# A change to a kernel

A Trainium2 kernel in raw Bass. Each change is traced through the code before it is run; then its result is given, and at the end why.

## The inputs

From the reference program:

~~~python
D_MODEL = 1024
BATCH = 1
SEQ = 512
DEPTH = 1
DEC_BATCH = 8
DEC_SEQ = 8
PAST_LEN = 2048
PAGE_SIZE = 128
H_A = 8
DH_A = D_MODEL // 16
A_W = H_A * DH_A
MOBA_BLOCK = 256
MOBA_TOPK = 3
MOBA_Q_CHUNK = 64
ROT_DIMS = DH_A // 4
ROPE_THETA = 500000.0
H_M = 4
DH_M = D_MODEL // 8
M_W = H_M * DH_M
MLSTM_CHUNK = 128
FORGET_BIAS_LO = 3.0
FORGET_BIAS_HI = 6.0
D_FF = 4 * D_MODEL
RMS_EPS = 1e-6
SPLIT_SIZES = (A_W, A_W, A_W, M_W, M_W, M_W, M_W, H_M, H_M, D_MODEL, D_MODEL)
D_IN = sum(SPLIT_SIZES)
kernel_name = 'moba_mlstm_gated_hybrid_step'
_drawn_inputs = setup_inputs
def setup_inputs(seed: int = 0) -> dict:
    key = jax.random.key(seed)
    ks = jax.random.split(key, 24)
    n_pages = PAST_LEN // PAGE_SIZE
    n_pool = (DEC_BATCH * n_pages * 5) // 4
    nrm = jax.random.normal
    f32 = jnp.float32
    x_prompt = nrm(ks[0], (BATCH, SEQ, D_MODEL), f32)
    x_sample = nrm(ks[1], (DEC_BATCH, DEC_SEQ, D_MODEL), f32)
    cache_k = nrm(ks[2], (n_pool, PAGE_SIZE, H_A, DH_A), f32)
    cache_v = nrm(ks[3], (n_pool, PAGE_SIZE, H_A, DH_A), f32)
    state_C = 0.3 * nrm(ks[4], (DEC_BATCH, H_M, DH_M, DH_M), f32)
    state_n = 0.3 * nrm(ks[5], (DEC_BATCH, H_M, DH_M), f32)
    state_m = nrm(ks[6], (DEC_BATCH, H_M), f32)
    page_table = jax.random.permutation(ks[7], n_pool)[:DEC_BATCH * n_pages].reshape(DEC_BATCH, n_pages).astype(jnp.int32)
    g_pre_mix = 1.0 + 0.05 * nrm(ks[8], (D_MODEL,), f32)
    w_in = nrm(ks[9], (D_MODEL, D_IN), f32) * D_MODEL ** -0.5
    b_if = jnp.concatenate([0.1 * nrm(ks[10], (H_M,), f32),
                            jnp.linspace(FORGET_BIAS_LO, FORGET_BIAS_HI, H_M, dtype=f32) + 0.1 * nrm(ks[11], (H_M,), f32)])
    w_attn_br = nrm(ks[12], (A_W, D_MODEL), f32) * A_W ** -0.5
    w_mlstm_br = nrm(ks[13], (M_W, D_MODEL), f32) * M_W ** -0.5
    w_out = nrm(ks[14], (D_MODEL, D_MODEL), f32) * D_MODEL ** -0.5
    g_post_mix = 1.0 + 0.05 * nrm(ks[15], (D_MODEL,), f32)
    g_pre_mlp = 1.0 + 0.05 * nrm(ks[16], (D_MODEL,), f32)
    w_up = nrm(ks[17], (D_MODEL, D_FF), f32) * D_MODEL ** -0.5
    w_down = nrm(ks[18], (D_FF, D_MODEL), f32) * D_FF ** -0.5
    g_post_mlp = 1.0 + 0.05 * nrm(ks[19], (D_MODEL,), f32)
    return {'x_prompt': x_prompt, 'x_sample': x_sample, 'cache_k': cache_k, 'cache_v': cache_v,
            'state_C': state_C, 'state_n': state_n, 'state_m': state_m, 'page_table': page_table,
            'g_pre_mix': g_pre_mix, 'w_in': w_in, 'b_if': b_if, 'w_attn_br': w_attn_br,
            'w_mlstm_br': w_mlstm_br, 'w_out': w_out, 'g_post_mix': g_post_mix, 'g_pre_mlp': g_pre_mlp,
            'w_up': w_up, 'w_down': w_down, 'g_post_mlp': g_post_mlp}
def setup_inputs(seed=0):
    import zlib
    import numpy as np
    out = dict(_drawn_inputs(seed))
    spreads = {}
    factors = {}
    for name, (base, spread) in spreads.items():
        noise = np.random.default_rng([zlib.crc32(name.encode()), seed]).standard_normal(out[name].shape)
        drawn = base * np.exp(spread * noise) if base else spread * noise
        out[name] = __import__('jax').numpy.asarray(drawn.astype(out[name].dtype))
    for name, factor in factors.items():
        out[name] = (out[name] * factor).astype(out[name].dtype)
    return out
~~~

## The kernel

This version passes the check below. Parts that the changes do not touch are left out, as marked.

~~~python
from contextlib import ExitStack, contextmanager
import concourse.bass as bass
from concourse import mybir
ALU = mybir.AluOpType
ACT = mybir.ActivationFunctionType
F32 = mybir.dt.float32
F32R = mybir.dt.float32r
I32 = mybir.dt.int32
X = mybir.AxisListType.X
NEG = -1.0e30
P = 128
D = 1024
KT = D // P
T = 512
PT = T // P
B, S = 8, 8
NS = B * S
NT = T + NS
HALFT = NT // 2
TILES = PT + 1
HA, DH = 8, 64
HP = HA // 2
HM, DM = 4, 128
# ... lines 24 to 26 left out
HALF = DH // 8
FF = 4096
EPS = 1e-6
CH = 512
QA, KA, VA, QM, KM, VM, OM = (CH * j for j in range(7))
IF0 = 7 * CH
GA0 = IF0 + 2 * HM
NSLOT = 4
AHEAD = 3
SC = DH ** -0.5
RING = 8
class Count:
    def __init__(self):
        self.base = self.n = self.per = 0
# ... lines 41 to 47 left out
class Counts:
    def __init__(self, eng):
        self.eng, self.of = eng, {}
# ... lines 51 to 53 left out
    def loop(self, times, per):
        with self.eng.Fori(0, times) as i:
            for name, k in per.items():
                c = self[name]
                c.base, c.n, c.per, c.i = c.base + c.n, 0, k, i
            yield i
            for name, k in per.items():
                c = self[name]
                assert c.n == k, (name, c.n, k)
                c.base, c.n, c.per, c.i = c.base + k * times, 0, 0, None
class Order:
    def __init__(self, eng, sem, count):
        self.eng, self.sem, self.count = eng, sem, count
# ... lines 67 to 75 left out
):
# ... lines 77 to 80 left out
    R4 = R3 + 2 * KT * NT * 4
    RW = R4 + TILES * D * 4
# ... lines 83 to 85 left out
    def sb(name, shape, dt=F32, region=None, offset=None):
        size = 4
        for s in shape[1:]:
            size *= s
        where = at[region] if offset is None else offset
        if offset is None:
            at[region] = (where + size + 31) // 32 * 32
            assert at[region] <= tops[region], (name, at[region], tops[region])
        return nc.alloc_sbuf_tensor_at(name, shape, dt, offset=where)
    def pair(name, shape, region):
        return sb(name + "_hi", shape, F32R, region), sb(name + "_lo", shape, F32R, region)
    hT = pair("hT", [P, KT, NT], "R1")
# ... lines 98 to 101 left out
    h2T = pair("h2T", [P, KT, NT], "R1")
    tok = sb("tok", [P, TILES, 7 * CH], F32, "R2")
    at["R2"] = R2
    uT = pair("uT", [P, KT, NT], "R2")
    u32 = sb("u32", [P, KT, NT], F32, offset=at["R2"])
    wide = sb("wide", [P, TILES, D], F32, "R2")
    xn = sb("xn", [P, TILES, D], F32, offset=R2 + 2 * KT * NT * 4)
    hole = [R2 + t * 7 * CH * 4 for t in range(PT)]
    sg = sb("sg", [P, 2 * KT * NT], F32, "R3")
    at["R3"] = R3
    hid = pair("hid", [P, KT, NT], "R3")
    x = sb("x", [P, TILES, D], F32, "R4")
    at["R4"] = R4
    qc = sb("qc", [P, PT, P], F32, "R4")
    kc = sb("kc", [P, PT, P], F32, "R4")
    vc = sb("vc", [P, PT, P], F32, "R4")
    QTp = sb("QTp", [P, T], F32, "R4")
    KTp = sb("KTp", [P, T], F32, "R4")
    pr = sb("pr", [P, 3, T], F32, "R4")
    prT = sb("prT", [P, 2, PT * P], F32, "R4")
    at["R4"] = R4
    mq = sb("mq", [P, HM, P], F32, "R4")
    mk = sb("mk", [P, HM, P], F32, "R4")
    mv = sb("mv", [P, HM, DM + 1], F32, "R4")
    mqT = sb("mqT", [P, HM, P], F32, "R4")
    mkT = sb("mkT", [P, HM, P], F32, "R4")
    CTn = sb("CTn", [P, HM, DM + 1], F32, "R4")
    gap = sb("gap", [P, HM, P], F32, "R4")
    wgt = sb("wgt", [P, HM, P], F32, "R4")
    mkw = sb("mkw", [P, HM, P], F32, "R4")
    mA = sb("mA", [P, HM, P], F32, offset=hole[0])
    mnum = sb("mnum", [P, HM, DM + 1], F32, offset=hole[0] + 2048)
    mout = sb("mout", [P, HM, DM], F32, offset=hole[1])
    mdg = sb("mdg", [P, HM, P], F32, offset=hole[1] + 2048)
    Cst = sb("Cst", [P, HM, DM], F32, offset=hole[1] + 4096)
    nst = sb("nst", [HM, DM], F32, offset=hole[2])
    at["R4"] = R4
    kring = sb("kring", [P, RING, CH], F32, "R4")
# ... lines 140 to 146 stand in the diff
    sA = sb("sA", [NS, HM, NS], F32, offset=base + 43776)
    sdg = sb("sdg", [NS, HM, NS], F32, offset=base + 44800)
    snum = sb("snum", [NS, HM, DM + 1], F32, offset=base + 45824)
    sout = sb("sout", [NS, HM, DM], F32, offset=base + 47904)
    sv = sb("sv", [NS, HM, DM + 1], F32, offset=base + 49952)
# ... lines 152 to 158 stand in the diff
    sO = sb("sO", [P, P], F32, offset=base + 45056)
    kb = sb("kb", [P, HP, S], F32, offset=base + 45568)
    assert 56128 <= PT * 7 * CH * 4
    w32 = sb("w32", [P, NSLOT, CH], F32, "RW")
    w_hi, w_lo = pair("w", [P, NSLOT, CH], "RW")
    gB = sb("gB", [P, D], F32, "RC")
    junk = sb("junk", [P, D], F32, "RC")
    snn = sb("snn", [B, HM * DM], F32, offset=at["RC"] - 4 * D)
# ... lines 167 to 172 left out
    same = sb("same", [NS, B, S], F32, "RC")
# ... lines 174 to 224 left out
    spowT = sb("spowT", [NS, P], F32, "RC")
# ... lines 226 to 230 left out
    ps = nc.alloc_psum_tensor("ps", [P, 8, CH], F32)
    def sem(name):
        if name not in names:
            names[name] = stack.enter_context(nc.semaphore(name))
        return names[name]
# ... lines 236 to 255 left out
    def w_high(eng, n, width=CH):
        c = n["w_step"]
        j = (c.base + c.n) % NSLOT
        u = n[f"slot{j}"]
        eng.wait_ge(sem(f"w_in{j}"), u.value(16, 16))
        eng.wait_ge(sem(f"w_used{j}"), u.value())
        eng.activation(w_hi[:, j, 0:width], w32[:, j, 0:width], ACT.Copy).then_inc(sem(f"w_high{j}"), 1)
        u.add()
        c.n += 1
    def w_low(eng, n, width=CH):
        c = n["w_step"]
        j = (c.base + c.n) % NSLOT
        u = n[f"slot{j}"]
        eng.wait_ge(sem(f"w_high{j}"), u.value(1, 1))
        eng.tensor_tensor(w_lo[:, j, 0:width], w32[:, j, 0:width], w_hi[:, j, 0:width].bitcast(F32),
                          ALU.subtract).then_inc(sem(f"w_split{j}"), 1)
        u.add()
        c.n += 1
# ... lines 274 to 283 left out
    def banks(*turns):
        free = {f"free{b}": sum(b < t for t in turns) for b in range(max(turns))}
        return free | {f"full{b}": sum(b < t - 1 for t in turns) for b in range(max(turns) - 1)}
    def fill(eng, n, b):
        eng.wait_ge(sem(f"free{b}"), n[f"free{b}"].value())
# ... lines 289 to 292 left out
    def drain(eng, n, b, last=False):
        if last:
            eng.wait_ge(sem(f"w_used{NSLOT - 1}"), n[f"slot{NSLOT - 1}"].value())
# ... lines 296 to 298 left out
    def drained(ins, n, b):
        ins.then_inc(sem(f"free{b}"), 1)
# ... lines 301 to 306 left out
    def tokens_chunk(eng, n, left, kt, ready=None):
# ... lines 308 to 322 left out
    def features_chunk(eng, n, right, kt, nts=4):
# ... lines 324 to 351 left out
    def norm_apply(eng, tag, src, dst):
        for t in range(TILES):
            r = rows(t)
            eng.scalar_tensor_tensor(out=dst[0:r, t, :], in0=src[0:r, t, :], scalar=rinv[0:r, t:t + 1],
                                     in1=gB[0:r, :], op0=ALU.mult, op1=ALU.mult).then_inc(sem("normed"), 1)
# ... lines 357 to 384 left out
    def all_out(eng, n):
        for b in range(8):
            eng.wait_ge(sem(f"free{b}"), n[f"free{b}"].value())
    def constants(eng):
# ... lines 389 to 392 left out
        for buf, v in fills:
            eng.memset(buf[tuple(slice(None) for _ in buf.shape)], v).then_inc(sem("filled"), 1)
# ... lines 395 to 427 left out
    def load_x(eng, tag, after=None):
# ... lines 429 to 433 left out
    def load_g(eng, g, name="g_in"):
        eng.dma_start(gB[:, :], g.rearrange("(a n) -> a n", a=1).broadcast_to([P, D])).then_inc(sem(name), 16)
    ALL8 = steps(8)
    def sp_project(eng, n):
        def w_rows(k, first, width=CH):
            return w_in[k * P:(k + 1) * P, first:first + width]
        with n.loop(7, ALL8) as c:
            for k in range(KT):
                w_load(eng, n, w_in[k * P:(k + 1) * P, bass.ds(c * CH, CH)])
        for k in range(KT):
            w_load(eng, n, w_rows(k, IF0, P))
        with n.loop(4, ALL8) as c:
            for k in range(KT):
                w_load(eng, n, w_in[k * P:(k + 1) * P, bass.ds(c * CH + GA0, CH)])
    def pe_project(eng, n):
        with n.loop(7, ALL8 | banks(TILES)):
            tokens_chunk(eng, n, hT, KT)
        features_chunk(eng, n, hT, KT, 1)
        with n.loop(4, ALL8 | banks(8)):
            features_chunk(eng, n, hT, KT)
# ... lines 454 to 462 left out
    def act_project(eng, n):
        with n.loop(7, ALL8 | banks(TILES)) as c:
            for _ in range(KT):
                w_high(eng, n)
            copy_tokens(eng, n, lambda t: tok[0:rows(t), t, bass.ds(c * CH, CH)], 0)
        for _ in range(KT):
            w_high(eng, n)
        for h in range(2):
            if h == 0:
                eng.wait_ge(sem("small_in"), 64)
            drain(eng, n, h, h == 1)
            drained(eng.activation(gates[:, h * HALFT:(h + 1) * HALFT], ps[0:2 * HM, h, 0:HALFT],
                                   ACT.Identity, bias=bif[:, :]), n, h)
        with n.loop(4, ALL8 | banks(8)) as c:
            for _ in range(KT):
                w_high(eng, n)
            for b in range(8):
                drain(eng, n, b, b == 7)
                dst = sg[:, bass.ds(c * (4 * NT) + (b // 2) * NT + (b % 2) * HALFT, HALFT)]
                drained(eng.activation(dst, ps[:, b, 0:HALFT], ACT.Sigmoid), n, b)
        projected(eng)
        for t, r in ((slice(0, PT), P), (slice(PT, TILES), NS)):
            eng.activation(tok[0:r, t, KM:KM + CH], tok[0:r, t, KM:KM + CH], ACT.Copy,
                           scale=DM ** -0.5).then_inc(sem("km_scaled"), 1)
            eng.activation(tok[0:r, t, OM:OM + CH], tok[0:r, t, OM:OM + CH],
                           ACT.Sigmoid).then_inc(sem("km_scaled"), 1)
    def dve_project(eng, n):
        with n.loop(7, ALL8 | banks(TILES)) as c:
            for _ in range(KT):
                w_low(eng, n)
            copy_tokens(eng, n, lambda t: tok[0:rows(t), t, bass.ds(c * CH, CH)], 1)
        for _ in range(KT):
            w_low(eng, n)
        for h in range(2):
            skip(n, h, h == 1)
        with n.loop(4, ALL8 | banks(8)):
            for _ in range(KT):
                w_low(eng, n)
            for b in range(8):
                skip(n, b, b == 7)
    def projected(eng, n_chunks=7):
        for t in range(TILES):
            eng.wait_ge(sem(f"free{t}"), FREE0[t] + n_chunks)
    FREE0 = [2, 2, 1, 1, 1, 1, 1, 1]
    def pool_rotary(eng):
        projected(eng)
        eng.wait_ge(sem("small_in"), 64)
        order = Order(eng, sem("rotated"), Count())
        for t, nt, r in ((slice(0, PT), PT, P), (slice(PT, TILES), 1, NS)):
            if nt == 1:
                heads = tok[0:r, PT, QA:QA + 2 * CH].rearrange("p (h d) -> p h d", d=DH)
                x1, x2 = heads[:, :, 0:HALF], heads[:, :, HALF:2 * HALF]
                shape = [r, 2 * HA, HALF]
                cos = rot[0:r, PT, 0:HALF].unsqueeze(1).broadcast_to(shape)
                sin = rot[0:r, PT, HALF:2 * HALF].unsqueeze(1).broadcast_to(shape)
                y = [b[0:r, 0, :, :] for b in rt]
            else:
                heads = tok[:, t, QA:QA + 2 * CH].rearrange("p t (h d) -> p t h d", d=DH)
                x1, x2 = heads[:, :, :, 0:HALF], heads[:, :, :, HALF:2 * HALF]
                shape = [r, PT, 2 * HA, HALF]
                cos = rot[0:r, t, 0:HALF].unsqueeze(2).broadcast_to(shape)
                sin = rot[0:r, t, HALF:2 * HALF].unsqueeze(2).broadcast_to(shape)
                y = [b[0:r, :, :, :] for b in rt]
            order(eng.tensor_tensor(y[0], x1, sin, ALU.mult))
            order(eng.tensor_tensor(y[1], x2, sin, ALU.mult))
            order(eng.tensor_tensor(y[2], x1, cos, ALU.mult))
            order(eng.tensor_tensor(y[3], x2, cos, ALU.mult))
            order(eng.tensor_tensor(x1, y[2], y[1], ALU.subtract))
            order(eng.tensor_tensor(x2, y[3], y[0], ALU.add))
        for dst, c in ((k_prompt, KA), (v_prompt, VA)):
            eng.dma_start(dst[0].rearrange("(t p) h d -> p t (h d)", p=P),
                          tok[:, 0:PT, c:c + CH]).then_inc(sem("kv_out"), 16)
        for dst, c in ((k_sample, KA), (v_sample, VA)):
            eng.dma_start(dst.rearrange("b s h d -> (b s) (h d)"),
                          tok[0:NS, PT, c:c + CH]).then_inc(sem("kv_out"), 16)
    ROTATED = 12
    def pool_heads(eng):
        with eng.Fori(0, HP) as i:
            eng.wait_ge(sem("a_turned"), i * 2)
            eng.tensor_copy(qc[:, :, :], tok[:, 0:PT, bass.ds(i * P + QA, P)]).then_inc(sem("a_copied"), 1)
            eng.tensor_copy(kc[:, :, :], tok[:, 0:PT, bass.ds(i * P + KA, P)]).then_inc(sem("a_copied"), 1)
            eng.wait_ge(sem("a_pv"), i * 8)
            eng.tensor_copy(vc[:, :, :], tok[:, 0:PT, bass.ds(i * P + VA, P)]).then_inc(sem("a_copied"), 1)
# ... lines 546 to 592 left out
    def act_prompt(eng):
        with eng.Fori(0, HP) as i:
# ... lines 595 to 611 left out
            eng.activation(attT_flat[0][:, bass.ds(i * NT, T)], ps[:, 7, :], ACT.Copy).then_inc(sem("a_high"), 1)
# ... lines 613 to 649 left out
        for b, c0 in ((0, QA), (1, KA)):
# ... lines 651 to 660 left out
        order(eng.scalar_tensor_tensor(out=lf[:, :, :], in0=f, scalar=-1.0, in1=f, op0=ALU.mult, op1=ALU.min))
# ... lines 662 to 674 left out
    def pool_mlstm(eng):
# ... lines 676 to 678 left out
        eng.memset(mv[:, :, DM:DM + 1], 1.0).then_inc(sem("m_set"), 1)
        eng.memset(CTn[:, :, :], 0.0).then_inc(sem("m_set"), 1)
        eng.memset(mprev[:, :], 0.0).then_inc(sem("m_set"), 1)
        with eng.Fori(0, PT) as c:
            eng.wait_ge(sem("m_update"), c)
            row = lambda c0: tok_flat[:, bass.ds(c * (7 * CH) + c0, CH)].rearrange("p (h d) -> p h d", d=DM)
            eng.tensor_copy(mq[:, :, :], row(QM)).then_inc(sem("m_copied"), 1)
            eng.tensor_copy(mk[:, :, :], row(KM)).then_inc(sem("m_copied"), 1)
            eng.tensor_copy(mv[:, :, 0:DM], row(VM)).then_inc(sem("m_copied"), 1)
# ... lines 688 to 692 left out
    def pe_mlstm(eng):
        eng.wait_ge(sem("m_set"), 3)
        eng.wait_ge(sem("a_out"), HP)
        with eng.Fori(0, PT) as c:
# ... lines 697 to 713 left out
            eng.wait_ge(sem("m_low"), c)
# ... lines 715 to 729 left out
            eng.wait_ge(sem("m_kw"), c + 1)
            for h in range(HM):
                mm = eng.matmul(two(3, h), mkw[:, h, :], mv[:, h, :], start=True, stop=True)
            mm.then_inc(sem("m_update"), 1)
            eng.wait_ge(sem("m_h"), c + 1)
# ... lines 735 to 759 left out
    def dve_mlstm(eng):
# ... lines 761 to 763 left out
        eng.wait_ge(sem("m_set"), 3)
        eng.wait_ge(sem("km_scaled"), 4)
        with eng.Fori(0, PT) as c:
# ... lines 767 to 773 left out
            eng.tensor_tensor(mdg[:, :, :], idb, wide_of(ma[:, :], P), ALU.mult).then_inc(sem("m_diag_a"), 1)
# ... lines 775 to 780 left out
            eng.tensor_tensor(mdg[:, :, :], idb, wide_of(mnM[:, :], P), ALU.mult).then_inc(sem("m_diag_M"), 1)
# ... lines 782 to 795 left out
            eng.tensor_tensor(mA[:, :, :], ps[:, 5, :].rearrange("p (h n) -> p h n", n=P), wgt[:, :, :],
                              ALU.mult).then_inc(sem("m_A"), 1)
            eng.wait_ge(sem("m_exps"), c + 1)
            eng.tensor_tensor(mkw[:, :, :], mk[:, :, :], wide_of(mev[:, 2, :], P), ALU.mult)\
               .then_inc(sem("m_kw"), 1)
# ... lines 801 to 804 left out
            for h in range(HM):
                ins = eng.scalar_tensor_tensor(out=mnum[:, h, :], in0=two(0, h), scalar=mev[:, 0, h:h + 1],
                                               in1=mnum[:, h, :], op0=ALU.mult, op1=ALU.add)
# ... lines 808 to 811 left out
            order(eng.scalar_tensor_tensor(out=mden[:, :], in0=mnum[:, :, DM], scalar=-1.0, in1=mnum[:, :, DM],
                                           op0=ALU.mult, op1=ALU.max))
            order(eng.tensor_tensor(mden[:, :], mden[:, :], mev[:, 1, :], ALU.max))
            order(eng.reciprocal(mden[:, :], mden[:, :]))
            for h in range(HM):
                ins = eng.scalar_tensor_tensor(
                    out=mout[:, h, :], in0=mnum[:, h, 0:DM], scalar=mden[:, h:h + 1],
                    in1=tok_flat[:, bass.ds(c * (7 * CH) + OM + h * DM, DM)], op0=ALU.mult, op1=ALU.mult)
            ins.then_inc(sem("m_h"), 1)
            eng.wait_ge(sem("m_update"), c + 1)
            for h in range(HM):
                order(eng.scalar_tensor_tensor(out=CTn[:, h, :], in0=CTn[:, h, :], scalar=mev[:, 3, h:h + 1],
                                               in1=two(3, h), op0=ALU.mult, op1=ALU.add)) if h < 2 else \
                    eng.scalar_tensor_tensor(out=CTn[:, h, :], in0=CTn[:, h, :], scalar=mev[:, 3, h:h + 1],
                                             in1=two(3, h), op0=ALU.mult, op1=ALU.add)
# ... lines 827 to 829 left out
            eng.tensor_tensor(ml_at(mlT, c)[1], ps[:, 5, :].rearrange("p (h n) -> p h n", n=P),
                              ml_at(mlT, c)[0].bitcast(F32), ALU.subtract).then_inc(sem("m_low"), 1)
            assert order.count.n == per, order.count.n
        eng.wait_ge(sem("m_C_ps"), 1)
        eng.tensor_copy(Cst[:, :, :], ps[:, 0, :].rearrange("p (h n) -> p h n", n=P)).then_inc(sem("m_Cout"), 1)
        eng.tensor_copy(nst[:, :], ps[0:HM, 1, 0:P]).then_inc(sem("m_Cout"), 1)
    def pool_mlstm_out(eng):
        eng.wait_ge(sem("m_Cout"), 2)
        eng.wait_ge(sem("m_state"), PT)
        eng.dma_start(C_prompt[0].rearrange("h d e -> d h e"), Cst[:, :, :]).then_inc(sem("m_out"), 16)
        eng.dma_start(n_prompt[0], nst[:, :]).then_inc(sem("m_out"), 16)
        eng.dma_start(m_prompt, mprev[0:1, :]).then_inc(sem("m_out"), 16)
# ... lines 842 to 859 stand in the diff
        eng.wait_ge(sem("small_in"), 64)
        eng.matmul(ps[0:NS, 2, 0:HM], sameT[:, :], smb[:, :], start=True, stop=True)
        eng.matmul(ps[0:NS, 2, 8:8 + HM], supper[:, :, :].rearrange("p b s -> p (b s)"), lf[0:NS, PT, :],
                   start=True, stop=True).then_inc(sem("m_b_ps"), 1)
        for b, c0 in ((0, QM), (1, KM)):
            for h in range(HM):
                mm = eng.transpose(ps[:, b, h * NS:(h + 1) * NS], tok[0:NS, PT, c0 + h * DM:c0 + (h + 1) * DM],
# ... lines 867 to 893 left out
        for h in range(HM):
# ... lines 895 to 898 left out
            mm.then_inc(sem("d_qC_ps"), 1)
# ... lines 900 to 907 left out
                   start=True, stop=True).then_inc(sem("d_dec_ps"), 1)
        eng.wait_ge(sem("m_kw"), PT + 1)
        eng.matmul(ps[0:B, 7, :], same[:, :, 0], sk[:, :, :].rearrange("p h d -> p (h d)"),
# ... lines 911 to 920 stand in the diff
            mm = eng.transpose(ps[:, 0, h * NS:(h + 1) * NS], sout[:, h, :], ident[0:NS, 0:NS])
        mm.then_inc(sem("m_hT_ps"), 1)
    def act_sample(eng):
# ... lines 924 to 929 stand in the diff
                           ACT.Copy).then_inc(sem("d_CT"), 1)
        eng.wait_ge(sem("m_gap"), PT + 1)
        for h in range(HM):
# ... lines 933 to 938 left out
    def dve_sample(eng):
        order = Order(eng, sem("m_steps"), Count())
        order.count.base = M_STEPS * PT
        r = slice(0, NS)
        eng.wait_ge(sem("m_out"), 48)
        eng.wait_ge(sem("m_set"), 3 + 4)
# ... lines 945 to 948 left out
        idb = ident[r, 0:NS].unsqueeze(1).broadcast_to([NS, HM, NS])
        eng.tensor_tensor(sdg[:, :, :], idb, wide_of(ma[r, :], NS), ALU.mult).then_inc(sem("m_diag_a"), 1)
# ... lines 951 to 956 left out
        def mask3(m):
            return m[:, :, :].rearrange("p b s -> p (b s)").unsqueeze(1).broadcast_to([NS, HM, NS])
# ... lines 959 to 964 left out
        order(eng.tensor_scalar(mnM[r, :], mM[r, 0, :], -1.0, None, ALU.mult))
        eng.tensor_tensor(sdg[:, :, :], idb, wide_of(mnM[r, :], NS), ALU.mult).then_inc(sem("m_diag_M"), 1)
# ... lines 967 to 975 left out
        order(eng.scalar_tensor_tensor(out=mex[r, 1, :], in0=mM[r, 0, :], scalar=-1.0, in1=mM[r, 1, :],
                                       op0=ALU.mult, op1=ALU.subtract))
# ... lines 978 to 982 left out
        eng.tensor_tensor(sA[:, :, :], bank3(7), swgt[:, :, :], ALU.mult).then_inc(sem("m_A"), 1)
        eng.wait_ge(sem("m_exps"), PT + 1)
        order(eng.tensor_copy(mnew[:, 0, :], mev[r, 3, :]))
        eng.tensor_tensor(sdecb[:, :, :], slast[:, :, 0:1].broadcast_to([NS, B, HM]),
                          mev[r, 3, :].unsqueeze(1).broadcast_to([NS, B, HM]), ALU.mult).then_inc(sem("d_decb"), 1)
        eng.tensor_tensor(sk[:, :, :], sk[:, :, :], wide_of(mev[r, 2, :], DM), ALU.mult).then_inc(sem("m_kw"), 1)
        for h in range(2, HM):
            eng.wait_ge(sem("d_qC_ps"), h - 1)
            eng.tensor_copy(sqp[:, h % 2, :].rearrange("p (b k) -> p b k", k=NS + S)[:, :, 0:S], sqT[:, h, :].rearrange("p (b s) -> p b s", s=S))\
               .then_inc(sem("d_qp"), 1)
        eng.wait_ge(sem("m_kw"), PT + 1)
# ... lines 994 to 997 left out
        for h in range(HM):
            ins = eng.scalar_tensor_tensor(out=snn[:, h * DM:(h + 1) * DM], in0=snn[:, h * DM:(h + 1) * DM],
                                           scalar=smn[:, 0, h:h + 1], in1=ps[0:B, 7, h * DM:(h + 1) * DM],
# ... lines 1001 to 1015 stand in the diff
        eng.wait_ge(sem("d_qC_ps"), HM)
        for h in range(0, HM, 2):
            order(eng.tensor_copy(snum[:, h:h + 2, :], ps[r, h // 2, 0:2 * (DM + 1)]
                                  .rearrange("p (h n) -> p h n", n=DM + 1)))
        for h in range(HM):
            order(eng.scalar_tensor_tensor(out=snum[:, h, :], in0=two(3, h, NS), scalar=mev[r, 0, h:h + 1],
                                           in1=snum[:, h, :], op0=ALU.mult, op1=ALU.add))
        order(eng.scalar_tensor_tensor(out=mden[r, :], in0=snum[:, :, DM], scalar=-1.0, in1=snum[:, :, DM],
                                       op0=ALU.mult, op1=ALU.max))
        order(eng.tensor_tensor(mden[r, :], mden[r, :], mev[r, 1, :], ALU.max))
        order(eng.reciprocal(mden[r, :], mden[r, :]))
        for h in range(HM):
            ins = eng.scalar_tensor_tensor(out=sout[:, h, :], in0=snum[:, h, 0:DM], scalar=mden[r, h:h + 1],
                                           in1=tok[r, PT, OM + h * DM:OM + (h + 1) * DM],
                                           op0=ALU.mult, op1=ALU.mult)
        ins.then_inc(sem("m_h"), 1)
        eng.wait_ge(sem("m_high"), PT + 1)
        eng.tensor_tensor(mlT[1][:, :, T:NT], ps[:, 0, 0:HM * NS].rearrange("p (h n) -> p h n", n=NS),
                          mlT[0][:, :, T:NT].bitcast(F32), ALU.subtract).then_inc(sem("m_low"), 1)
    def act_states_out(eng):
        eng.wait_ge(sem("d_C"), HM)
        eng.wait_ge(sem("d_n"), 1)
        eng.dma_start(C_sample.rearrange("b h d e -> d (b h) e"), sC[:, :, :]).then_inc(sem("d_out"), 16)
# ... lines 1039 to 1075 stand in the diff
        times = B - 2
        if order:
            c = order.count
            c.base, c.n = c.base + c.n, 0
            c.per = DVE_STEPS
        with eng.Fori(0, times) as i:
# ... lines 1082 to 1084 left out
        if order:
            assert c.n == DVE_STEPS, c.n
            c.base, c.n, c.per, c.i = c.base + DVE_STEPS * times, 0, 0, None
# ... lines 1088 to 1090 left out
    def wait(eng, name, value):
        if not isinstance(value, int) or value > 0:
            eng.wait_ge(sem(name), value)
    def sown_by(batch):
        return min(batch, B) if isinstance(batch, int) else batch
    def pe_decode(eng):
        eng.wait_ge(sem("m_low"), PT + 1)
        eng.wait_ge(sem("d_C"), HM)
        eng.wait_ge(sem("v_free"), 2)
# ... lines 1100 to 1106 stand in the diff
                    mm = eng.transpose(ps[:, h, j * P:(j + 1) * P],
                                       kring[:, (g % 2) * 4 + j, h * P:(h + 1) * P], ident[:, :])
                if h < HP - 1:
                    mm.then_inc(sem("p_kT_ps"), 1)
            mm.then_inc(sem("k_free"), 1)
        def own(k):
            wait(eng, "p_q", k * 3 + 3)
            wait(eng, "p_O", k - 1)
# ... lines 1115 to 1118 left out
        def score(k, g):
            wait(eng, "p_kT_act", k * 8 + 2 * g + 2)
            wait(eng, "p_kT_dve", k * 8 + 2 * g + 2)
            wait(eng, "p_S", k * GROUPS + max(g - 1, 0))
# ... lines 1123 to 1126 left out
        def turn_probs(v, g):
            wait(eng, "p_exp", v * BLOCKS + 2 * g + 2)
            wait(eng, "p_PT", v * GROUPS + g)
            for j in range(4):
                c = (4 * g + j) * P
                if g == 0 and j == 3:
                    wait(eng, "p_own", v + 1)
                    wait(eng, "p_low", v * 2)
                    wait(eng, "p_sown", sown_by(v + 2))
                mm = eng.transpose(ps[:, 6, j * P:(j + 1) * P], sS[:, c:c + P], ident[:, :])
            mm.then_inc(sem("p_PT_ps"), 1)
# ... lines 1138 to 1151 stand in the diff
            for h in range(HP):
                mm = eng.matmul(ps[32 * h:32 * h + 32, 7, 0:P], spowT[:, 32 * h:32 * h + 32],
                                tok[0:NS, PT, VA + h * P:VA + (h + 1) * P], start=False, stop=True)
            mm.then_inc(sem("p_O_ps"), 1)
        def turn_out(o):
            wait(eng, "p_O", o + 1)
            wait(eng, "p_sown", sown_by(o + 3))
# ... lines 1159 to 1164 left out
                    (values, v, 3), (own_values, v)]
            for step, batch, *g in plan:
                if batch is not None:
                    step(batch, *g)
# ... lines 1169 to 1174 stand in the diff
                wait(eng, "p_kT_ps", k * 12 + 3 * g + h + 1)
                wait(eng, "p_S_ps", k * GROUPS + max(g - 1, 0))
                eng.activation(kT[:, g % 2, h, :], ps[:, h, :], ACT.Copy).then_inc(sem("p_kT_act"), 1)
        def scores(k, g):
            wait(eng, "p_S_ps", k * GROUPS + g + 1)
            wait(eng, "p_PT_ps", k * GROUPS + (g + 1 - GROUPS))
            eng.activation(sS[:, g * CH:(g + 1) * CH], ps[:, 4 + g % 2, :], ACT.Copy).then_inc(sem("p_S"), 1)
        def exps(v, g):
            if g == 0:
                wait(eng, "p_bias", v + 1)
# ... lines 1185 to 1187 left out
                               accum_out=srs[:, n:n + 1]).then_inc(sem("p_exp"), 1)
        def own(v):
            eng.activation(spow[:, bass.ds(v * S, S)], sown[:, :], ACT.Exp, bias=snx[:, :], scale=SC,
                           accum_out=srs[:, BLOCKS:BLOCKS + 1]).then_inc(sem("p_own"), 1)
# ... lines 1192 to 1198 stand in the diff
            wait(eng, "p_OT_ps", o + 1)
            for k in range(2):
                g = slice(k * DH, (k + 1) * DH)
                eng.activation(out_cols(attT[0], o, g), turned_out(k), ACT.Copy).then_inc(sem("p_high"), 1)
# ... lines 1203 to 1211 left out
    def out_cols(dst, b, g):
        return dst[g, :, bass.ds(b * S + T, S)]
    def turned_out(k):
        g = slice(k * DH, (k + 1) * DH)
        return ps[g, 7, 3 * P:4 * P].rearrange("p (h n) -> p h n", n=32)[:, :, k * S:(k + 1) * S]
    def dve_decode(eng):
        order = Order(eng, sem("p_steps"), Count())
        eng.wait_ge(sem("v_free"), 2)
        eng.wait_ge(sem("p_mask_ps"), 1)
        eng.tensor_copy(ownmask[:, :], ps[:, 6, 0:S]).then_inc(sem("p_mask"), 1)
        eng.wait_ge(sem("p_mask"), 1)
        def queries(k):
            wait(eng, "p_S_ps", k * GROUPS)
            wait(eng, "p_own_ps", k)
            for j in range(2):
                g = slice(j * DH, (j + 1) * DH)
                eng.tensor_copy(qb[g, :, j * S:(j + 1) * S], QTs[g, :, bass.ds(k * S, S)]).then_inc(sem("p_q"), 1)
            eng.tensor_copy(kb[:, :, :], KTs[:, :, bass.ds(k * S, S)]).then_inc(sem("p_q"), 1)
        def keys(k, g):
            for h in (1, 3):
                if h == 1:
                    wait(eng, "p_kT_ps", k * 12 + 3 * g + 2)
                else:
                    wait(eng, "k_free", k * GROUPS + g + 1 + 2)
                wait(eng, "p_S_ps", k * GROUPS + max(g - 1, 0))
                eng.tensor_copy(kT[:, g % 2, h, :], ps[:, h, :]).then_inc(sem("p_kT_dve"), 1)
        def own(k):
            wait(eng, "p_own_ps", k + 1)
            eng.tensor_tensor(snext[:, :], ps[:, 7, P:P + S], ownmask[:, :], ALU.add).then_inc(sem("p_sown"), 1)
            wait(eng, "p_sown", k + 1)
            order(eng.tensor_reduce(smax[:, BLOCKS:BLOCKS + 1], snext[:, :], X, ALU.max))
        def reduce(k, g):
            s = sS[:, g * CH:(g + 1) * CH].rearrange("p (n k) -> p n k", k=2 * PAGE)
            wait(eng, "p_S", k * GROUPS + g + 1)
# ... lines 1246 to 1248 left out
        def choose(k):
            wait(eng, "p_own", k)
            order(eng.tensor_copy(sown[:, :], snext[:, :]))
            full = [P, BLOCKS, BLOCKS]
            of_n = ssum[:, :].unsqueeze(2).broadcast_to(full)
            of_m = ssum[:, :].unsqueeze(1).broadcast_to(full)
            order(eng.tensor_tensor(seq[:, :, :], of_m, of_n, ALU.is_equal))
            order(eng.tensor_tensor(seq[:, :, :], seq[:, :, :], earlier[:, :, :], ALU.mult))
# ... lines 1257 to 1259 left out
            order(eng.tensor_scalar(sneg[:, :], srank[:, :], TOPK - 0.5, NEG, ALU.is_gt, ALU.mult))
            order(eng.tensor_tensor(smax[:, 0:BLOCKS], smax[:, 0:BLOCKS], sneg[:, :], ALU.add))
            order(eng.tensor_reduce(smx[:, :], smax[:, :], X, ALU.max))
            order(eng.tensor_scalar(snx[:, :], smx[:, :], -SC, None, ALU.mult))
            order(eng.memset(spow[:, :], 0.0))
            eng.tensor_scalar(sbias[:, :], sneg[:, :], snx[:, :], None, ALU.add).then_inc(sem("p_bias"), 1)
        def own_probs(v):
            wait(eng, "p_ownT_ps", v + 1)
            eng.tensor_copy(spowT[:, :], ps[0:NS, 7, 2 * P:3 * P]).then_inc(sem("p_ownT"), 1)
        def total(v):
            wait(eng, "p_exp", v * BLOCKS + BLOCKS)
            wait(eng, "p_own", v + 1)
            order(eng.tensor_reduce(srt[:, :], srs[:, :], X, ALU.add))
            order(eng.reciprocal(sri[:, :], srt[:, :]))
        def divide(v):
            wait(eng, "p_O_ps", v + 1)
            eng.tensor_scalar(sO[:, :], ps[:, 7, 0:P], sri[:, :], None, ALU.mult).then_inc(sem("p_O"), 1)
        def out(o):
            wait(eng, "p_high", o * 2 + 2)
# ... lines 1279 to 1290 left out
    MERGE = steps(8) | banks(8, 8)
    def merge_rows(k, c):
        w = w_attn_br if k < 4 else w_mlstm_br
        return w[(k % 4) * P:(k % 4 + 1) * P, c * CH:(c + 1) * CH]
    def sp_merge_first(eng, n):
        for k in range(AHEAD):
            w_load(eng, n, merge_rows(k, 0))
    def sp_merge_rest(eng, n):
        for c in range(2):
            for k in range(AHEAD if c == 0 else 0, 8):
                w_load(eng, n, merge_rows(k, c))
        with n.loop(2, ALL8) as c:
            for k in range(KT):
                w_load(eng, n, w_out[k * P:(k + 1) * P, bass.ds(c * CH, CH)])
    def pe_merge(eng, n):
        with n.loop(2, MERGE):
# ... lines 1307 to 1309 left out
        with n.loop(2, ALL8 | banks(TILES)):
            tokens_chunk(eng, n, uT, KT)
    def u_at(dst, c, b):
        return dst[:, bass.ds(c * (4 * NT) + (b // 2) * NT + (b % 2) * HALFT, HALFT)]
    uT_flat = [a[:, :, :].rearrange("p k n -> p (k n)") for a in uT]
    u32_flat = u32[:, :, :].rearrange("p k n -> p (k n)")
    sgm = sg[:, KT * NT:2 * KT * NT]
    def act_merge(eng, n):
        with n.loop(2, MERGE) as c:
            for _ in range(4):
                w_high(eng, n)
            for b in range(8):
                skip(n, b, b == 7)
            for _ in range(4):
                w_high(eng, n)
# ... lines 1325 to 1327 left out
                eng.activation(u_at(uT_flat[0], c, b), u_at(u32_flat, c, b), ACT.Copy).then_inc(sem("u_high"), 1)
        with n.loop(2, ALL8 | banks(TILES)) as c:
            for _ in range(KT):
                w_high(eng, n)
            copy_tokens(eng, n, lambda t: wide[0:rows(t), t, bass.ds(c * CH, CH)], 0)
        merged_norm_act(eng, n)
    def dve_merge(eng, n):
        with n.loop(2, MERGE) as c:
            for _ in range(4):
                w_low(eng, n)
            for b in range(8):
                drain(eng, n, b, b == 7)
                drained(eng.tensor_tensor(u_at(u32_flat, c, b), ps[:, b, 0:HALFT], u_at(sg, c, b), ALU.mult), n, b)
            for _ in range(4):
                w_low(eng, n)
            for b in range(8):
                drain(eng, n, b, b == 7)
                drained(eng.tensor_tensor(u_at(sgm, c, b), ps[:, b, 0:HALFT], u_at(sgm, c, b), ALU.mult), n, b)
                eng.wait_ge(sem(f"free{b}"), n[f"free{b}"].value())
# ... lines 1347 to 1352 left out
        with n.loop(2, ALL8 | banks(TILES)) as c:
            for _ in range(KT):
                w_low(eng, n)
            copy_tokens(eng, n, lambda t: wide[0:rows(t), t, bass.ds(c * CH, CH)], 1)
        merged_norm_dve(eng, n)
    def wide_whole(eng, n):
        for t in range(TILES):
            eng.wait_ge(sem(f"free{t}"), n[f"free{t}"].value())
# ... lines 1361 to 1381 left out
    MLP = steps(32) | banks(8, 8, TILES, TILES)
    rl = sb("rl", [P, 8, HALFT], F32, offset=R2)
# ... lines 1384 to 1396 left out
    def pe_mlp(eng, n):
        def body(i, last):
            for c in range(2):
                features_chunk(eng, n, h2T, KT)
            tokens_chunk(eng, n, hid, KT, lambda k: eng.wait_ge(sem("hid_low"), i * 16 + 2 * k + 2))
# ... lines 1402 to 1426 left out
    def dve_mlp(eng, n):
        def body(i, last):
            for c in range(2):
                for _ in range(KT):
                    w_low(eng, n)
                for b in range(9):
                    if b < 8:
                        eng.wait_ge(sem(f"free{b}"), n[f"free{b}"].value(1, 1))
                        skip(n, b, b == 7)
                        eng.tensor_tensor(rl[:, b, :], rl[:, b, :], rl[:, b, :], ALU.mult).then_inc(sem("hid_sq"), 1)
                    if b >= 1:
# ... lines 1438 to 1440 left out
                        half = slice((u % 2) * HALFT, (u % 2 + 1) * HALFT)
# ... lines 1442 to 1464 left out
    def sp_out(eng):
# ... lines 1466 to 1472 left out
        eng.wait_ge(sem("m_out"), 48)
        eng.wait_ge(sem("d_out"), 48)
    with stack:
        block = stack.enter_context(nc.Block())
        @block.sync
        def _(eng):
# ... lines 1479 to 1484 left out
            eng.wait_ge(sem("k_free"), 2 + B * GROUPS)
# ... lines 1486 to 1490 left out
        def _(eng):
            constants(eng)
            eng.wait_ge(sem("normed"), TILES)
            load_g(eng, g_post_mix)
# ... lines 1495 to 1500 stand in the diff
            load_g(eng, g_pre_mlp)
            eng.wait_ge(sem("normed"), 3 * TILES)
            load_g(eng, g_post_mlp)
        @block.scalar
        def _(eng):
# ... lines 1506 to 1513 left out
            for _ in range(AHEAD):
                w_high(eng, n)
# ... lines 1516 to 1527 left out
        def _(eng):
# ... lines 1529 to 1533 left out
            for _ in range(AHEAD):
                w_low(eng, n)
# ... lines 1536 to 1546 left out
        def _(eng):
# ... lines 1548 to 1561 left out
def rotary_table():
    import numpy as np
    half = HALF
# ... lines 1565 to 1589 left out
~~~

## The check

Each version is built for the chip and then run in the instruction-level simulator with its race detector on. The run must end, and the outputs must be finite and agree with the reference within bounds. A version can fail by a data race, a semaphore race, a deadlock, NaN or inf, wrong values, a read of memory that it has not written, or a refusal by the build. The simulator fills memory that was never written with NaN and refuses most reads of bytes that still belong to an earlier tile.

## Change 1, to the kernel above

~~~diff
--- before.py
+++ after.py
@@ -140,7 +140,8 @@
     base = R2
     sC = sb("sC", [P, B * HM, DM], F32, offset=base)
     sCT = sb("sCT", [P, B * HM, DM + 1], F32, offset=base + 16384)
-    skw = sb("skw", [NS, B, DM], F32, offset=base + 32896 + 32)
+    skw = [sb("skw0", [NS, B, DM], F32, offset=base + 32896 + 32),
+           sb("skw1", [NS, B, DM], F32, offset=R4 + RING * CH * 4)]
     sqp = sb("sqp", [P, 2, B * (NS + S)], F32, offset=base + 37120)
     sgap = sb("sgap", [NS, HM, NS], F32, offset=base + 41728)
     swgt = sb("swgt", [NS, HM, NS], F32, offset=base + 42752)
@@ -152,7 +153,8 @@
     sk = sb("sk", [NS, HM, DM], F32, offset=base + 52032)
     sqT = sb("sqT", [P, HM, NS], F32, offset=base + 54080)
     skT = sb("skT", [P, HM, NS], F32, offset=base + 55104)
-    vring = sb("vring", [P, RING, CH], F32, offset=base)
+    vrings = (sb("vring0", [P, RING, CH], F32, offset=RW + NSLOT * CH * 4),
+              sb("vring1", [P, RING, CH], F32, offset=base))
     kT = sb("kT", [P, 2, HP, CH], F32, offset=base + 16384)
     sS = sb("sS", [P, PAST], F32, offset=base + 32768)
     sPT = sb("sPT", [P, 2, 4, P], F32, offset=base + 40960)
@@ -842,18 +844,25 @@
     def sp_states(eng):
         eng.wait_ge(sem("m_copied"), 3 * PT)
         eng.wait_ge(sem("m_low"), PT)
-        eng.wait_ge(sem("m_out"), 48)
         eng.dma_start(sC[:, :, :], state_C.rearrange("b h d e -> d (b h) e")).then_inc(sem("d_C_in"), 16)
         eng.dma_start(snn[:, :], state_n.rearrange("b h e -> b (h e)")).then_inc(sem("d_n_in"), 16)
     def pool_states(eng):
+        row = lambda c0: tok[0:NS, PT, c0:c0 + CH].rearrange("p (h d) -> p h d", d=DM)
         eng.wait_ge(sem("m_copied"), 3 * PT)
-        eng.wait_ge(sem("m_low"), PT)
-        eng.wait_ge(sem("m_out"), 48)
-        row = lambda c0: tok[0:NS, PT, c0:c0 + CH].rearrange("p (h d) -> p h d", d=DM)
+        eng.tensor_copy(sk[:, :, :], row(KM)).then_inc(sem("m_set"), 1)
         eng.memset(sv[:, :, DM:DM + 1], 1.0).then_inc(sem("m_set"), 1)
         eng.tensor_copy(sv[:, :, 0:DM], row(VM)).then_inc(sem("m_set"), 1)
-        eng.tensor_copy(sk[:, :, :], row(KM)).then_inc(sem("m_set"), 1)
+        eng.wait_ge(sem("m_h"), PT)
         eng.memset(sqp[:, :, :], 0.0).then_inc(sem("m_set"), 1)
+    def pool_keys_by_batch(eng):
+        eng.wait_ge(sem("m_kw"), PT + 1)
+        eng.wait_ge(sem("d_qC_ps"), HM)
+        for h in range(HM):
+            if h >= 2:
+                eng.wait_ge(sem("m_update"), PT + h - 1)
+            eng.tensor_tensor(skw[h % 2][:, :, :], sk[:, h, :].unsqueeze(1).broadcast_to([NS, B, DM]),
+                              same[:, :, 0:1].broadcast_to([NS, B, DM]), ALU.mult).then_inc(sem("d_kwb"), 1)
+    update_banks = [(5, 6), (7, 2), (5, 6), (7, 2)]
     def pe_sample(eng):
         eng.wait_ge(sem("m_Cout"), 2)
         eng.wait_ge(sem("m_low"), PT)
@@ -911,10 +920,13 @@
                    start=True, stop=True).then_inc(sem("d_n_ps"), 1)
         for h in range(HM):
             eng.wait_ge(sem("d_kwb"), h + 1)
-            eng.wait_ge(sem("d_C"), h)
+            if h == 1:
+                eng.wait_ge(sem("d_n"), 1)
+            if h >= 2:
+                eng.wait_ge(sem("d_C"), h - 1)
             for k in range(2):
-                mm = eng.matmul(ps[:, 5 + k, :], tok[0:NS, PT, VM + h * DM:VM + (h + 1) * DM],
-                                skw[:, 4 * k:4 * k + 4, :].rearrange("p b d -> p (b d)"), start=True, stop=True)
+                mm = eng.matmul(ps[:, update_banks[h][k], :], tok[0:NS, PT, VM + h * DM:VM + (h + 1) * DM],
+                                skw[h % 2][:, 4 * k:4 * k + 4, :].rearrange("p b d -> p (b d)"), start=True, stop=True)
             mm.then_inc(sem("m_update"), 1)
         eng.wait_ge(sem("m_h"), PT + 1)
         for h in range(HM):
@@ -924,6 +936,7 @@
         eng.wait_ge(sem("m_qT_ps"), PT + 1)
         eng.activation(sqT[:, :, :], ps[:, 0, 0:HM * NS].rearrange("p (h n) -> p h n", n=NS), ACT.Copy)\
            .then_inc(sem("m_qT"), 1)
+        eng.wait_ge(sem("m_out"), 48)
         for g in range(B):
             eng.wait_ge(sem("d_CT_ps"), g + 1)
             eng.activation(sCT[:, g * HM:(g + 1) * HM, 0:DM], ps[:, 3 + g % 2, :].rearrange("p (h n) -> p h n", n=P),
@@ -1001,15 +1014,11 @@
                                            op0=ALU.mult, op1=ALU.add)
         ins.then_inc(sem("d_n"), 1)
         for h in range(HM):
-            if h:
-                eng.wait_ge(sem("m_update"), PT + h)
-            eng.tensor_tensor(skw[:, :, :], sk[:, h, :].unsqueeze(1).broadcast_to([NS, B, DM]),
-                              same[:, :, 0:1].broadcast_to([NS, B, DM]), ALU.mult).then_inc(sem("d_kwb"), 1)
             eng.wait_ge(sem("m_update"), PT + h + 1)
             for b in range(B):
                 j = b * HM + h
                 ins = eng.scalar_tensor_tensor(out=sC[:, j, :], in0=sC[:, j, :], scalar=sdec[:, j:j + 1],
-                                               in1=ps[:, 5 + b // 4, (b % 4) * DM:(b % 4 + 1) * DM],
+                                               in1=ps[:, update_banks[h][b // 4], (b % 4) * DM:(b % 4 + 1) * DM],
                                                op0=ALU.mult, op1=ALU.add)
             ins.then_inc(sem("d_C"), 1)
         eng.wait_ge(sem("m_num_ps"), PT + 1)
@@ -1039,37 +1048,35 @@
         eng.dma_start(n_sample.rearrange("b h e -> b (h e)"), snn[:, :]).then_inc(sem("d_out"), 16)
         eng.dma_start(m_sample, smn[:, 1, :]).then_inc(sem("d_out"), 16)
     GROUPS = NPAGE // 4
-    def pages(eng, pool, ring, arrived, free, b):
+    def pages(eng, pool, slots, arrived, free, b):
         flat = pool.rearrange("n p h d -> n p (h d)")
         for g in range(GROUPS):
             for j in range(4):
                 page = eng.value_load(pt_sb[0:1, bass.ds(b * NPAGE + g * 4 + j, 1)],
                                       min_val=0, max_val=pool.shape[0] - 1)
-                slot = (g % 2) * 4 + j
+                h = g % len(slots)
                 if j == 0:
                     eng.wait_ge(sem(free), b * GROUPS + g + 1)
-                eng.dma_start(ring[:, slot, :], flat[bass.ds(page, 1), :, :].rearrange("a p n -> (a p) n"))\
-                   .then_inc(sem(f"{arrived}{g % 2}"), 16)
-    def group_in(eng, arrived, b, g):
-        eng.wait_ge(sem(f"{arrived}{g % 2}"), b * 128 + 64 * (g // 2) + 64)
+                eng.dma_start(slots[h][:, j, :], flat[bass.ds(page, 1), :, :].rearrange("a p n -> (a p) n"))\
+                   .then_inc(sem(f"{arrived}{h}"), 16)
+    kslots = [kring[:, 4 * h:4 * h + 4, :] for h in range(2)]
+    vslots = [vrings[h // 2][:, 4 * (h % 2):4 * (h % 2) + 4, :] for h in range(GROUPS)]
     def sp_keys(eng):
         eng.wait_ge(sem("small_in"), 64)
         with eng.Fori(0, B) as b:
-            pages(eng, cache_k, kring, "k_in", "k_free", b)
+            pages(eng, cache_k, kslots, "k_in", "k_free", b)
     def pool_values(eng):
         eng.wait_ge(sem("m_C_ps"), 1)
-        eng.wait_ge(sem("m_Cout"), 2)
         for half in range(2):
             eng.memset(spow[:, half * (NS // 2):(half + 1) * (NS // 2)], 0.0).then_inc(sem("k_free"), 1)
-        pool_states(eng)
-        eng.wait_ge(sem("m_low"), PT + 1)
-        eng.wait_ge(sem("d_C"), HM)
+            eng.memset(spowT[:, half * (P // 2):(half + 1) * (P // 2)], 0.0).then_inc(sem("v_free"), 1)
+        pool_keys_by_batch(eng)
         eng.wait_ge(sem("d_out"), 48)
-        for half in range(2):
-            eng.memset(spowT[:, half * (P // 2):(half + 1) * (P // 2)], 0.0).then_inc(sem("v_free"), 1)
+        for h in (2, 3):
+            eng.memset(vslots[h][0:1, 0, 0:1], 0.0).then_inc(sem("v_free"), 1)
         eng.wait_ge(sem("small_in"), 64)
         with eng.Fori(0, B) as b:
-            pages(eng, cache_v, vring, "v_in", "v_free", b)
+            pages(eng, cache_v, vslots, "v_in", "v_free", b)
     def in_turn(eng, body, order=None):
         body(0, None, None)
         body(1, 0, None)
@@ -1100,7 +1107,7 @@
         eng.matmul(ps[:, 6, 0:S], rep8[:, :], own8[:, :], start=True, stop=True).then_inc(sem("p_mask_ps"), 1)
         eng.wait_ge(sem("p_mask"), 1)
         def turn(k, g):
-            group_in(eng, "k_in", k, g)
+            wait(eng, f"k_in{g % 2}", k * 128 + 64 * (g // 2) + 64)
             for h in range(HP):
                 wait(eng, "p_kT_act" if h % 2 == 0 else "p_kT_dve", k * 8 + max(2 * (g - 1) + h // 2 + 1, 0))
                 for j in range(4):
@@ -1138,14 +1145,14 @@
         def turn_own(v):
             eng.transpose(ps[0:NS, 7, 2 * P:3 * P], spow[:, :], ident[:, :]).then_inc(sem("p_ownT_ps"), 1)
         def values(v, g):
-            group_in(eng, "v_in", v, g)
+            wait(eng, f"v_in{g}", v * 64 + 64)
             wait(eng, "p_PT", v * GROUPS + g + 1)
             if g == 0:
                 wait(eng, "p_ownT", v + 1)
             for j in range(4):
                 for h in range(HP):
                     mm = eng.matmul(ps[32 * h:32 * h + 32, 7, 0:P], sPT[:, g % 2, j, 32 * h:32 * h + 32],
-                                    vring[:, (g % 2) * 4 + j, h * P:(h + 1) * P],
+                                    vslots[g][:, j, h * P:(h + 1) * P],
                                     start=(g == 0 and j == 0), stop=False)
             mm.then_inc(sem("v_free"), 1)
         def own_values(v):
@@ -1169,6 +1176,7 @@
         in_turn(eng, body)
         eng.wait_ge(sem("p_low"), 2 * B)
     def act_decode(eng):
+        eng.wait_ge(sem("m_low"), PT + 1)
         eng.wait_ge(sem("v_free"), 2)
         def keys(k, g):
             for h in (0, 2):
@@ -1192,7 +1200,7 @@
         def probs(v, g):
             wait(eng, "p_PT_ps", v * GROUPS + g + 1)
             if g >= 2:
-                wait(eng, "v_free", v * GROUPS + g - 1 + 2)
+                wait(eng, "v_free", v * GROUPS + g - 1 + 4)
             eng.activation(sPT[:, g % 2, :, :], ps[:, 6, :].rearrange("p (j n) -> p j n", n=P), ACT.Copy)\
                .then_inc(sem("p_PT"), 1)
         def out(o):
@@ -1495,6 +1503,7 @@
             pool_rotary(eng)
             pool_heads(eng)
             pool_mlstm(eng)
+            pool_states(eng)
             pool_mlstm_out(eng)
             pool_values(eng)
             eng.wait_ge(sem("normed"), 2 * TILES)
~~~

### Trace

1. Hunks in order.
- `skw` becomes two buffers: base+32928, and `R4 + RING*CH*4`.
- `vring` becomes `vring0` at `RW + NSLOT*CH*4` and `vring1` at base.
- `sp_states` loses its wait on `m_out`. `pool_states` is reordered and waits `m_h` PT. New `pool_keys_by_batch` and `update_banks`.
- `pe_sample`: update banks (5,6),(7,2) and new `d_n`, `d_C` waits.
- `act_sample`: new wait `m_out` 48.
- `dve_sample`: the `skw` multiply leaves; the bank index changes.
- `pages` takes `slots`, with semaphores `v_in0..3`. `pool_values` gives four `v_free` credits, two of them early.
- `turn` and `values` wait by name; `act_decode` waits `m_low` PT+1; `probs` uses +4.
- `pool_states` is called before `pool_mlstm_out`.

2. `skw1`: R4 holds TILES*D*4 = 20480 bytes. 16384 + 8*128*4 = 20480, an exact fit, past `kring`. It overlays the tail of `wgt` (14400..16448) and `mkw` (16448..18496). Could these still be read? Pool waits `m_kw` PT+1. DVE raises that after its prompt loop, whose last trip waits `m_update` PT, PE's last read of `mkw`. Closed.

3. `pool_states` early. Tile 3 of `tok` starts at byte 43008; within a tile QM is 6144..8192, KM ..10240, VM ..12288, OM ..14336. `sv` is at 6944..9008 and `sk` at 9024..11072 of tile 3: QM, KM and VM, all read by the copies that `m_copied` 3*PT counts. `sqp` is 37120..41728, in tile 2 at 8448..13056, and reaches OM, which `mout` reads; `wait_ge(sem("m_h"), PT)` precedes its memset. `m_set` still gains four, and DVE waits 3+4. Closed.

4. `sp_states` without `m_out`: `sC` is 0..16384. `Cst` is at 18432 and `nst` at 28672, outside it. `mout` at 14336..16384 is read by PE before the result that `m_low` PT covers. `sCT` (16384..32896) does cover `Cst` and `nst`; ACT waits `m_out` 48 before its copies and DVE already did. Closed.

5. Update banks.
- h=0 uses 5,6.
- h=1 uses 7,2. Bank 7 holds the n sum, read by the `snn` instructions that raise `d_n`; PE waits `d_n` 1.
- h=2 waits `d_C` 1, the release of 5,6.
- h=3 waits `d_C` 2, the release of 7,2.

Pool's `skw[0]` at h=2 waits `m_update` PT+1, and `skw[1]` at h=3 waits PT+2. Bank 2's decay reader is in left-out lines; `sdec` is used only after `d_n` in DVE's printed order. No cycle: Pool needs `m_kw` and `d_qC_ps`, both raised before PE waits `d_kwb`.

6. Value credits. Slot g in batch b is reusable after `values(b-1, g)`: v_free = 4 + 4(b-1) + g + 1 = 4b+g+1, exactly the wait in `pages`. b=0: 1,2,3,4. b=1, g=0: 5. b=7, g=3: 32. `probs` at v=0, g=2 waits 5, `values(0,0)`. Each arrival semaphore gets 64 a batch, matching `v * 64 + 64`. Closed.

7. Early `v_free` 2 lets decode start before `d_out`. `kT` and `sS` lie at 16384 and above, outside `sC`, which `d_out` reads. ACT waits `m_low` PT+1; DVE raised that itself; PE waits `d_C` HM. `vring1` at 0..16384 waits `d_out` 48 through credits 3 and 4. Closed.

8. `vring0`. RW holds `w32` (0..8192), `w_hi` (8192..16384) and `w_lo` (16384..24576). `vring0` is 8192..24576: all of `w_hi` and `w_lo`. Are these dead between projection and merge? The printed users: `w_high` and `w_low` write slot `(c.base + c.n) % NSLOT`, and both the ACT and DVE programs contain `for _ in range(AHEAD)` with AHEAD = 3.

9. Effect of the three extra splits. Loads: project 7*8 + 8 + 4*8 = 96. Splits in `act_project`: 56 + 8 + 32 = 96, plus three extra. If the extra three come before projection, ACT and DVE run three steps ahead, and their final three (steps 96, 97, 98, slots 0, 1, 2) split what `sp_merge_first` loads: `for k in range(AHEAD): w_load(... merge_rows(k, 0))`. Then `w_hi` and `w_lo` slots 0..2 hold live merge weights through the whole attention.

10. Where are the extra splits? Lines 1506 to 1513 and 1529 to 1533 are left out, so the order is not printed. The DVE program has only five lines before its loop. Making `n`, the first norm, `dve_project`, the prompt attention, `dve_mlstm`, `dve_sample` and `dve_decode` need at least seven calls. With one call a line, the DVE loop lies before decode. Ten or so lines follow it, enough for projection to MLP. The counts of `w_load` and `w_low` agree with a lead carried from projection. `drain` with `last` also tolerates the lead: it waits only for slot 3, and after eight steps starting at 3 that slot has advanced by two in both counts. This is an inference from line counts.

11. Follow it. Pool's first value pages go to `vslots[0]` and `vslots[1]`, which are `vring0` slots 0..3 (`w_hi` 0..3) and 4..7 (`w_lo` 0..3). Eight batches overwrite them. After decode, PE's first merge chunk sees `w_split0..2` already satisfied by the early splits. It multiplies by V cache pages in place of `w_attn_br` rows 0..383 of column chunk 0. The `w32` copy survives, but nothing splits it again.

12. Would a race be reported instead? The early splits precede the mLSTM work on ACT and DVE, and PE's projection reads precede its `m_C_ps`, for which Pool waits before any page. PE's merge reads come after its waits on `v_in0` and `v_in1`. So the accesses appear ordered. The pages are written and finite, so neither NaN nor an unwritten read arises.

13. Weighing. Banks, credits and the moved states close. The riskiest access is `vring0` over `w_hi` and `w_lo`. If the AHEAD splits were after decode, it would be safe, because `w32` is spared. The line counts place them earlier, which spoils the first three merge weights. The forecast is finite, wrong outputs.

Verdict before the run: it gives wrong values (chance of passing: 36 in 100).

### Result

The version failed with a semaphore race.

~~~text
SemaphoreRace: PE (I-5935) increments semaphore 147:v_free from 4 to 5 and is not ordered after Pool (I-8520)'s wait for it >= 3, which can be met by Pool (I-1302) (incremented it to 3) and also by this update: on hardware the wait may pass after either.
~~~

## Trying a fix

PE's update of `v_free` from 4 to 5 is the one `values(0, 0)` makes. It depends on the pages counted by `v_in0`, which Pool issues after its wait for 1. Pool's wait for 3, for group 2, stands later in the loop. Nor is the update ordered after the third credit: that is now the completion of a `memset` on `vslots[2]`, and issuing page DMAs behind it does not wait for it. PE's own wait for `v_free` 2 covers only the `spowT` credits. The change's split into two early and two late credits set this off. Every page DMA has to follow all four credits. Pool can supply that by waiting for 4 before its loop; a wait for 4 on PE would hold its early decode back until `d_out`.

~~~diff
--- before.py
+++ after.py
@@ -1075,4 +1075,5 @@
         for h in (2, 3):
             eng.memset(vslots[h][0:1, 0, 0:1], 0.0).then_inc(sem("v_free"), 1)
+        eng.wait_ge(sem("v_free"), 4)
         eng.wait_ge(sem("small_in"), 64)
         with eng.Fori(0, B) as b:
~~~

Pool alone raises the first four credits, so the wait for 4 cannot deadlock on PE. Each page then follows it, and update 5 follows `v_in0`, hence every credit counted by the waits for 1 to 4. Later PE updates follow one another. No space or count changes. The main risk is a second fault hidden by the first: `vring0` over `w_hi` and `w_lo`, which likely hold three early merge weights and would then give wrong values. Chance of passing: 38 in 100.

The patched version read memory that it had not written, or went out of bounds.

~~~text
RuntimeError: Attempt to read data for sbuf tensor w_hi_113 (id: 70) accessed memory that's potentially conflicting with
  - vring0_105 (line 94, 
~~~

### A second try, on top of the first

The semaphore race is gone, so the first cause held; it hid the overlay that steps 8 to 11 feared. The message is cut, but it names a read of `w_hi` conflicting with `vring0`. At `RW + NSLOT * CH * 4`, `vring0` covers all of `w_hi` and `w_lo`. Likely the lead of `AHEAD` splits already left three merge weights there before decode, and the merge reads bytes that V pages took. The line at fault is that placement. Two four-slot buffers of 8192 bytes fit elsewhere: base+45696 to 53888, from the end of `kb` over `snum`, `sout`, `sv` and `sk`; and 63488 to 71680, the QM to OM columns of the last `tok` tile. With a Pool wait for `m_low` PT+1 besides `d_out`, their last readers are done.

~~~diff
--- before.py
+++ after.py
@@ -154,6 +154,7 @@
     sqT = sb("sqT", [P, HM, NS], F32, offset=base + 54080)
     skT = sb("skT", [P, HM, NS], F32, offset=base + 55104)
-    vrings = (sb("vring0", [P, RING, CH], F32, offset=RW + NSLOT * CH * 4),
-              sb("vring1", [P, RING, CH], F32, offset=base))
+    vring0 = (sb("vring0a", [P, 4, CH], F32, offset=base + 45696),
+              sb("vring0b", [P, 4, CH], F32, offset=base + (PT * 7 * CH + QM) * 4))
+    vring1 = sb("vring1", [P, RING, CH], F32, offset=base)
     kT = sb("kT", [P, 2, HP, CH], F32, offset=base + 16384)
     sS = sb("sS", [P, PAST], F32, offset=base + 32768)
@@ -1061,5 +1062,5 @@
                    .then_inc(sem(f"{arrived}{h}"), 16)
     kslots = [kring[:, 4 * h:4 * h + 4, :] for h in range(2)]
-    vslots = [vrings[h // 2][:, 4 * (h % 2):4 * (h % 2) + 4, :] for h in range(GROUPS)]
+    vslots = [v[:, :, :] for v in vring0] + [vring1[:, 4 * h:4 * h + 4, :] for h in range(2)]
     def sp_keys(eng):
         eng.wait_ge(sem("small_in"), 64)
@@ -1076,4 +1077,5 @@
             eng.memset(vslots[h][0:1, 0, 0:1], 0.0).then_inc(sem("v_free"), 1)
         eng.wait_ge(sem("v_free"), 4)
+        eng.wait_ge(sem("m_low"), PT + 1)
         eng.wait_ge(sem("small_in"), 64)
         with eng.Fori(0, B) as b:
~~~

The V pages no longer touch `w_hi` or `w_lo`, and all sixteen slots remain. `m_low` PT+1 follows the last reads of `sout` and of the OM columns; `d_out` follows the update matmuls that read VM. The VA columns that `own_values` reads end where `vring0b` begins. The added wait precedes every value page and depends on none, so no cycle. The risk is a left-out buffer or reader inside the two new ranges. Chance of passing: 80 in 100.

The patched version passed the check.

Past the race, the first try's run showed the overlay; with both patched the check passes, and nothing was run on a chip. Both faults are cured and all sixteen slots stay. The wait for `m_low` PT+1 puts back one that the change took out of `pool_values`. Whether that wait is needed was not tested alone. "Every page DMA has to follow all four credits" is too strong: for each of Pool's first four waits, PE's first update must be ordered after the wait or after the credits that the wait counts. A wait for 4 on PE would hold early decode back only at the start of `pe_decode`; in front of `values(0, 0)` it would not, since that step already needs pages issued after `d_out`. `vring0a` also covers the last 128 bytes of `sdg`, which the second try does not list; the readers of `sdg` are in left-out lines. The early splits remain a guess at left-out lines, which the refusal supports.

## Why change 1 failed

The rule is the checker's: for a wait for at least a count, an increment that was not counted is safe if it is ordered after the wait or after the increments that the wait counted. Before the change both start credits were `spowT` memsets, and `wait_ge(sem("v_free"), 2)` in `pe_decode` covered them all.

The second rule is that the simulator refuses most reads of bytes that now belong to another tile. Weights split ahead keep their bytes live until the merge multiplies with them. Before the change `vring` lay at `base`, clear of `w_hi` and `w_lo`.

On a chip a late memset could zero one element of a landed page. The Trainium skill says a DMA issue and an engine instruction need a semaphore to be ordered by completion, but no page tells whether the delay ever allows it: unclear, not run.

The trace in hindsight. The forecast of wrong values missed the failure that came first. Step 6 listed the page waits 1, 2, 3, 4 and `probs` at 5, then wrote "Closed": it checked totals and assumed each credit had a fixed author. Asking which increment can satisfy 3 would have shown the race. Step 7 treated credits 3 and 4 as the gate for `vring1`; that protection came from Pool's own earlier `d_out` wait. Step 12 weighed only data accesses, and step 13 again said that the credits close, which is false.

Steps 8 to 11 found the second fault, which the first try's run then showed. Its form was missed: step 12 expected finite, wrong outputs, but the simulator refused the read of `w_hi`. That refusal supports the inference of step 10, though the left-out lines are still not shown.

To carry over. When increments of a semaphore are added or moved, check for each wait that every increment it does not count is ordered after the wait or after the increments that it counts, not only that the totals agree. Before laying a buffer over another, check that nothing already written there is still to be read.
